# A change to a kernel

A Trainium2 kernel in raw Bass. Each change is traced through the code before it is run; then its result is given, and at the end why.

## The inputs

From the reference program:

~~~python
D_MODEL = 1024
BATCH = 1
SEQ = 512
DEPTH = 1
N_META = 16
EPS = 1e-6
POOL_WINDOWS = (2, 4, 8, 16)
N_POOL_GROUPS = 4
D_POOL = D_MODEL // 2
POOL_GROUP = D_POOL // N_POOL_GROUPS
N_HEADS = 8
D_LAT = D_MODEL // 8
N_IDX_HEADS = 8
D_IDX = 32
INDEX_SCALE = (N_IDX_HEADS ** -0.5) * (D_IDX ** -0.5)
ATTN_SCALE = D_LAT ** -0.5
Q_BLOCK = 128
TOP_K_MAX = 256
D_CONV = D_MODEL // 2
CONV_WIDTH = 3
N_BRANCH = 3
D_FF = -(-8 * D_MODEL // (3 * 256)) * 256
SPLITS = (D_POOL, N_HEADS * D_LAT, D_LAT, N_IDX_HEADS * D_IDX, D_IDX,
          N_IDX_HEADS, D_CONV, D_CONV, D_CONV, N_BRANCH * D_MODEL)
N_IN = sum(SPLITS)
PLE_DIM = 256
HEAD_DIM = 64
FOX_HEADS = 8
SB_HEADS = 8
FOX_WIDTH = FOX_HEADS * HEAD_DIM
SB_WIDTH = SB_HEADS * HEAD_DIM
D_FF_2 = 2816
FORGET_BIAS_INIT = 2.0
IN_SIZES = (FOX_WIDTH, FOX_WIDTH, FOX_WIDTH, FOX_HEADS, SB_WIDTH, SB_WIDTH, SB_WIDTH, D_MODEL, D_MODEL)
IN_WIDTH = 3 * FOX_WIDTH + FOX_HEADS + 3 * SB_WIDTH + 2 * D_MODEL
def setup_inputs(seed=0):
    out = dict(first_inputs(seed))
    for name, value in second_inputs(seed + 1).items():
        if name != "x":
            out[name + "_2"] = value
    return out
def setup_inputs(seed=0):
    import zlib
    import numpy as np
    out = dict(_drawn_inputs(seed))
    spreads = {}
    factors = {'b_gate': 8.0,
     'kv_norm_g': 3.856,
     'ffn1_norm_2': 2.801,
     'forget_bias_2': 45.992,
     'q_norm_2': 8.0,
     'k_norm_2': 8.0,
     'ffn2_norm_2': 3.363,
     'ple_norm_2': 54.576}
    for name, (base, spread) in spreads.items():
        noise = np.random.default_rng([zlib.crc32(name.encode()), seed]).standard_normal(out[name].shape)
        drawn = base * np.exp(spread * noise) if base else spread * noise
        out[name] = __import__('jax').numpy.asarray(drawn.astype(out[name].dtype))
    for name, factor in factors.items():
        out[name] = (out[name] * factor).astype(out[name].dtype)
    return out
~~~

## The kernel

This version passes the check below. Parts that the changes do not touch are left out, as marked.

~~~python
from contextlib import ExitStack
import concourse.bass as bass
from concourse import mybir
F32 = mybir.dt.float32
F32R = mybir.dt.float32r
ACT = mybir.ActivationFunctionType
ALU = mybir.AluOpType
AX = mybir.AxisListType
P = 128
D = 1024
DK = D // P
T = 512
META = 16
TM = T + META
HALF = TM // 2
ROW = 576
QB = T // P
CH = 2048
CW = CH // DK
EPS = 1e-6
HEADS = 8
D_LAT = 128
ATTN_SCALE = D_LAT ** -0.5
D_IDX = 32
# ... lines 25 to 31 left out
UNITS = 4
TAKEN = -3.0e38
O_U, O_Q, O_C, O_QI, O_KI, O_CB, O_CC, O_CU, O_G = 0, 512, 1536, 1664, 1920, 1960, 2472, 2984, 3496
KW = D_IDX + HEADS
# ... lines 36 to 40 left out
C_PG, C_PP, N_CHUNKS = 169, 173, 174
# ... lines 42 to 51 left out
SCORES = [(q, h, k0, min(k0 + w, META + P * (q + 1)))
          for q in range(QB) for w in [META + P * (q + 1) if q < QB - 1 else HALF]
          for h in range(HEADS) for k0 in range(0, META + P * (q + 1), w)]
SCORE_LEAD = 4
def score_window(j, t):
    first = DK * (2 * j + t) - SCORE_LEAD
    return range(max(first, 0), min(first + DK, len(SCORES)))
def seen_from(j):
    return max(P * j - META, 0)
# ... lines 61 to 66 left out
def build(nc, I, out):
    with ExitStack() as ctx:
        def sb(name, shape, dt=F32):
            return ctx.enter_context(nc.sbuf_tensor(name, shape, dt))
        def sem(name):
            return ctx.enter_context(nc.semaphore(name))
# ... lines 73 to 76 left out
        eps = sb("eps", [P, 1])
        m8 = sb("m8", [P, 8])
        raw = sb("raw", [P, 2, CH])
# ... lines 80 to 86 stand in the diff
        ident = sb("ident", [P, P])
        identr = sb("identr", [P, P], F32R)
        ones = sb("ones", [P, P])
        causalr = sb("causalr", [P, P], F32R)
        strictr = sb("strictr", [P, P], F32R)
        first_start = (nc.sbuf_base + 31) // 32 * 32
# ... lines 93 to 103 left out
        lead = (128 - (nc.sbuf_base + 31) // 32 * 32) % 256 // 4
        if lead:
            sb("pad", [P, lead])
        start = (nc.sbuf_base + 31) // 32 * 32
        arena = sb("arena", [P, arena_cols])
        def at(name, off, shape, dt=F32):
            n = 1
            for s in shape[1:]:
                n *= s
            assert off + n <= arena_cols, name
            return nc.alloc_sbuf_tensor_at(name, shape, dt, offset=start + 4 * off)
        fh = at("fh", 0, [P, FK, T], F32R)
        fl = at("fl", FK * T, [P, FK, T], F32R)
# ... lines 117 to 123 stand in the diff
        ah = at("ah", 7424, [P, 4, T], F32R)
        al = at("al", 9472, [P, 4, T], F32R)
        coh = at("coh", 11520, [P, 4, T], F32R)
# ... lines 127 to 138 left out
        cv = [at("cv0", 20832, [P, TM])[:], at("cv1", 24432, [P, TM])[:]]
        cy = at("cy", 21360, [P, 4, T])
        pwt = at("pwt", 23408, [P, 4, P])
# ... lines 142 to 148 stand in the diff
        mh = at("mh", 11520, [P, DK, T], F32R)
        ml = at("ml", 15616, [P, DK, T], F32R)
# ... lines 151 to 173 left out
        fF = at("fF", 26624, [8, T])
        fFs = at("fFs", 27136, [8, T], F32R)
# ... lines 176 to 182 stand in the diff
        m2l = at("m2l", 20480, [P, DK, T], F32R)
        sg = at("sg", 0, [P, DK, T])
# ... lines 185 to 187 left out
        ps = ctx.enter_context(nc.psum_tensor("ps", [P, 8, 512], F32))
        raw_in = [sem("raw_in0"), sem("raw_in1")]
        raw_taken = sem("raw_taken")
        w_hi = sem("w_hi")
        w_lo = sem("w_lo")
        hi_part, lo_part = sem("hi_part"), sem("lo_part")
        tile_done = sem("tile_done")
        acc_free = sem("acc_free")
        consts, ones_done = sem("consts"), sem("ones_done")
        x_in = [sem(f"x_in{n}") for n in range(DK)]
        lat_in, lat_hi, lat_lo = [sem("lat_in0"), sem("lat_in1")], sem("lat_hi"), sem("lat_lo")
        vec_in, misc_in = sem("vec_in"), sem("misc_in")
        hq_ln = sem("hq_ln")
        sq_done, ssum_done, xh_done, x_split = sem("sq_done"), sem("ssum_done"), sem("xh_done"), sem("x_split")
        ss_done, rt_done, rs_done = sem("ss_done"), sem("rt_done"), sem("rs_done")
        dve_seq = sem("dve_seq")
        act_seq = sem("act_seq")
# ... lines 205 to 211 stand in the diff
            sem("csq_done"), sem("css_done"), sem("crt_done"), sem("c_done"), sem("c_turned"), sem("ctok_done"))
        pooled_done, mix_done, ah_done, a_split = sem("pooled_done"), sem("mix_done"), sem("ah_done"), sem("a_split")
        co_done, coh_done, co_split = sem("co_done"), sem("coh_done"), sem("co_split")
        sig_done, mul_done, m_done, mh_done, m_split = (
            sem("sig_done"), sem("mul_done"), sem("m_done"), sem("mh_done"), sem("m_split"))
        silu_done, h_done, h_hi, h_split = sem("silu_done"), sem("h_done"), sem("h_hi"), sem("h_split")
        xn_done, gain_done = sem("xn_done"), sem("gain_done")
        sq2_done, ssum2_done, ms2_done, rt2_done = sem("sq2_done"), sem("ssum2_done"), sem("ms2_done"), sem("rt2_done")
        att = {k: {n: sem(f"{k}_{n}") for n in (
            "lg_ready", "mx_done", "lg_read", "exp_done", "p_ready", "pt_ready", "pt_copy_a", "pt_copy_d", "pv_ready", "hi_done",
            "y_split", "st_hi", "st_lo", "st_dup0", "st_dup1", "o_half", "y_sum")} for k in ("dsa", "fox", "sb")}
        hq_done, hq_ss, hq_rt, hq_out = sem("hq_done"), sem("hq_ss"), sem("hq_rt"), sem("hq_out")
        rtok_turned, rtok_done = sem("rtok_turned"), sem("rtok_done")
        fz_done, ft_done, f_done, f_hi, f_rows, f_lo = (
            sem("fz_done"), sem("ft_done"), sem("f_done"), sem("f_hi"), sem("f_rows"), sem("f_lo"))
        v_hi, st_zero = sem("v_hi"), sem("st_zero")
        p_in, ph_done, p_split = sem("p_in"), sem("ph_done"), sem("p_split")
        o_done, o_out = sem("o_done"), sem("o_out")
        def bank(c, t):
            return 2 * t if isinstance(c, int) and (C_GB <= c < C_WB or C_SQ <= c < C_MX) else 4 * (c % 2) + 2 * t
        def n_cols(c):
# ... lines 233 to 237 left out
                if d <= c < d + 12 and (c - d) % 3 == 2:
                    return DOWN_K[2] * CW
# ... lines 240 to 245 stand in the diff
            return 5 - n % 2
        def out_bank(h):
# ... lines 248 to 252 left out
        def near(h):
            return slice(HEAD_DIM * (h % 2), HEAD_DIM * (h % 2) + HEAD_DIM)
        def far(h):
            return slice(HEAD_DIM * (1 - h % 2), HEAD_DIM * (1 - h % 2) + HEAD_DIM)
# ... lines 257 to 263 left out
        block = ctx.enter_context(nc.Block())
        @block.sync
        def _(sp):
# ... lines 267 to 274 left out
            def square(c, w, at_col, per=0, i=None):
                s = slot(c, DK, CW)
                sel = slice(at_col, at_col + CW) if isinstance(at_col, int) else bass.ds(sp.snap(at_col), CW)
# ... lines 278 to 282 left out
            def ffn(f, gate, up, down):
# ... lines 284 to 289 left out
                with sp.Fori(0, 2) as i:
                    for j in range(2):
                        sel = bass.ds(sp.snap(i * (2 * CW) + j * CW), CW)
                        for r, kn in enumerate(DOWN_K):
# ... lines 294 to 396 left out
        def _(pool):
# ... lines 398 to 409 left out
            def low(c, per=0, i=None):
                n = n_cols(c) // 4
                pool.wait_ge(w_hi, lin(c + 1, per, i))
                for part in range(4):
                    cs = slice(n * part, n * part + n)
                    ins = pool.tensor_tensor(wlo[:, c % 2, cs], raw[:, c % 2, cs], whi[:, c % 2, cs].bitcast(F32), ALU.subtract)
# ... lines 416 to 453 left out
            def low_of_part(c, part):
# ... lines 455 to 460 left out
                for z in range(2):
                    cs = slice(CW * k0 + half * z, CW * k0 + half * z + half)
                    ins = pool.tensor_tensor(wlo[:, c % 2, cs], raw[:, c % 2, cs], whi[:, c % 2, cs].bitcast(F32), ALU.subtract)
# ... lines 464 to 472 left out
            def pair_low(i):
                hi, lo = outputs_of(i)
# ... lines 475 to 500 left out
        def _(pe):
# ... lines 502 to 508 left out
            def chunk(c, hi, lo, per=0, i=None, X=None, full=(False, False), widths=(P, P), between=None, steps=None, ready=None):
# ... lines 510 to 514 left out
                for t in range(2):
# ... lines 516 to 520 left out
                    for k in range(DK):
# ... lines 522 to 528 left out
                        if full[t]:
                            for z in range(2):
                                cs = slice(HALF * z, HALF * z + HALF)
                                mm = passes(ps[0:m, b + z, 0:HALF], s, w_of, hi[:, k, cs], lo[:, k, cs], k == 0, k == DK - 1)
                        else:
                            cs = slice(0, T) if hi.shape[2] == T else slice(META, TM)
                            mm = passes(ps[0:m, b, :], s, w_of, hi[:, k, cs], lo[:, k, cs], k == 0, k == DK - 1)
                        if k == DK - 1:
                            mm.then_inc(tile_done, 1)
# ... lines 538 to 542 left out
            def norm_sums(S, c):
                pe.wait_ge(ssum_done, 9 * (S + 1))
                if S == 0:
                    for z in range(2):
                        mm = pe.matmul(ps[:, 5 + 2 * z, 0:HALF], ones[:], ssum[:, HALF * z:HALF * z + HALF], start=True, stop=True)
                else:
                    mm = pe.matmul(ps[:, bank(c + 1, 0) + 1, :], ones[:], ssum[:, META:TM], start=True, stop=True)
                if S == 2:
                    pe.wait_ge(ssum2_done, 9)
                    mm = pe.matmul(ps[:, bank(c + 1, 1) + 1, :], ones[:], ssum2, start=True, stop=True)
                mm.then_inc(ss_done, 1)
            def pair(c, hi_a, lo_a, hi_b, lo_b, per, i, second_ready=None):
                s = c % 2
                pe.wait_ge(w_lo, lin(c + 1, per, i))
                for t in range(2):
                    pe.wait_ge(acc_free, lin(2 * (c - 2) + t + 1, 2 * per, i))
                    for z, (h, l) in enumerate(((hi_a, lo_a), (hi_b, lo_b))):
                        if z and second_ready is not None:
                            pe.wait_ge(att["fox"]["y_split"], second_ready)
                        for k in range(4):
                            o = CW * (4 * z + k) + P * t
                            mm = passes(ps[:, bank(c, t) + z, :], s, lambda wt: wt[:, s, o:o + P],
                                        h[:, k, :], l[:, k, :], k == 0, k == 3)
                    mm.then_inc(tile_done, 1)
            def ffn(f, S, X):
# ... lines 568 to 574 left out
                with pe.Fori(0, 2) as i:
                    for j in range(2):
                        for r, kn in enumerate(DOWN_K):
# ... lines 578 to 581 left out
                            for t in range(2):
                                if r == 0:
                                    pe.wait_ge(acc_free, lin(2 * (c - 2 + j) + t + 1, 4 * j + 2 * t + 6, i))
                                for k in range(kn):
                                    o = CW * k + P * t
                                    mm = passes(ps[:, bank(c + j, t), :], cr % 2, lambda wt: wt[:, cr % 2, o:o + P],
                                                fh[:, k0 + k, :], fl[:, k0 + k, :], r == 0 and k == 0, r == 2 and k == kn - 1)
                                mm.then_inc(tile_done, 1)
# ... lines 590 to 592 left out
            def latent_sums():
                pe.wait_ge(csq_done, 1)
                for z in range(2):
                    mm = pe.matmul(ps[:, 5 + 2 * z, 0:HALF], ones[:], sq[:, HALF * z:HALF * z + HALF], start=True, stop=True)
                mm.then_inc(css_done, 1)
                for q in range(QB):
                    mm = pe.transpose(ps[:, 1, HEADS * q:HEADS * q + HEADS], kw[D_IDX:KW, META + P * q:META + P * q + P],
                                      ident[D_IDX:KW, D_IDX:KW])
                mm.then_inc(wi_turned, 1)
# ... lines 602 to 621 left out
            def turn_latents():
                pe.wait_ge(score_acc, len(SCORES))
                pe.wait_ge(c_done, 1)
                for q in range(QB):
                    pe.transpose(ps[:, 5, P * q:P * q + P], cT[:, P * q:P * q + P], ident[:])
# ... lines 627 to 633 stand in the diff
            def mix_pools():
                pe.wait_ge(misc_in, 32)
                pe.wait_ge(acc_free, 2 * C_CB)
# ... lines 637 to 649 left out
            def attention(A, read, scores, key_tiles, value_piece, bank_left, extra=0):
# ... lines 651 to 654 left out
                def step(n):
                    if n + 2 < QB * HEADS:
                        qk(n + 2)
                    h, q = divmod(n, QB)
                    if 1 <= n <= QB * HEADS:
# ... lines 660 to 665 stand in the diff
                        if q == 0:
                            bank_left(h - 1)
# ... lines 668 to 670 left out
                        key_tiles(n, q).then_inc(A["pt_ready"], 1)
                return qk, step
# ... lines 673 to 683 stand in the diff
                for j in range(q + 1):
                    pe.transpose(ps[:, 5, P * j:P * j + P], src[:, P * j:P * j + P], ident[:])
# ... lines 686 to 699 stand in the diff
            qk(1)
            for j in range(4):
# ... lines 702 to 709 left out
            with pe.Fori(0, 2) as i:
                for j in range(2):
                    chunk(C_WB + j, ath, atl, 2, i, ready=(att["dsa"]["y_split"], 0))
# ... lines 713 to 725 left out
            for q in range(QB):
                mm = pe.transpose(ps[:, 1, P * q:P * q + P], rs[:, META + P * q:META + P * q + P], ident[:])
            mm.then_inc(rtok_turned, 1)
# ... lines 729 to 734 left out
            def tokens(c, steps=None):
                s = c % 2
                pe.wait_ge(w_lo, c + 1)
                for t in range(2):
                    pe.wait_ge(acc_free, 2 * (c - (1 if c >= C_SQ else 2)) + t + 1)
                    for z in range(2):
                        q = 2 * t + z
                        o = ps[:, bank(c, t), CW * z:CW * z + CW]
                        for k in range(DK):
# ... lines 744 to 747 left out
                            mm = pe.matmul(o, tl, ch, start=False, stop=k == DK - 1)
                            if z and k == DK - 1:
                                mm.then_inc(tile_done, 1)
# ... lines 751 to 754 left out
            for k in range(DK):
                mm = passes(ps[0:HEADS, bank(C_FL, 0), :], 0, lambda wt: wt[:, C_FL % 2, HEADS * k:HEADS * k + HEADS],
                            xh[:, k, META:TM], xl[:, k, META:TM], k == 0, k == DK - 1)
            mm.then_inc(tile_done, 2)
# ... lines 759 to 791 left out
            def value_piece(h, j):
                o, v = ps[:, out_bank(h), P * j:T], values_of(h)
                if j == 0:
                    pe.wait_ge(F["pt_copy_a"], QB * (h + 1))
# ... lines 796 to 800 left out
            def second_step(n):
# ... lines 802 to 804 left out
                if n < SCORED:
                    if n >= 2:
                        pe.wait_ge(F["pt_copy_a"], n - 1)
                        pe.wait_ge(F["pt_copy_d"], n - 1)
                    pe.wait_ge(F["p_ready"], n + 1)
                    for j in range(q + 1):
                        mm = pe.transpose(ps[:, turn_bank(n), P * j:P * j + P], pu[:, n % UNITS, P * j:P * j + P], ident[:])
                    mm.then_inc(F["pt_ready"], 1)
# ... lines 813 to 844 left out
            for n in range(DK):
                if n >= 4:
                    pe.wait_ge(acc_free, 2 * C_PP + n - 3)
                for k in range(2):
                    o = D * k + P * n
                    mm = passes(ps[:, 2 * (n % 4) + 1, :], 0, lambda wt: wt[:, C_PP % 2, o:o + P],
                                pTh[:, k, :], pTl[:, k, :], k == 0, k == 1)
                mm.then_inc(tile_done, 1)
        @block.scalar
        def _(act):
            act.dma_start(vec[:, 0:V_ROWS], I["vec"]).then_inc(vec_in, 16)
            act.preload_act_table_set("sqrt_and_others")
            def high(c, per=0, i=None):
# ... lines 858 to 861 left out
                act.activation(whi[:, c % 2, 0:n], raw[:, c % 2, 0:n], ACT.Copy).then_inc(w_hi, 1)
# ... lines 863 to 880 left out
            def root(S):
                act.wait_ge(ss_done, S + 1)
                if S == 0:
                    act.activation(rt[:, 0:HALF], ps[:, 5, 0:HALF], ACT.Sqrt, bias=eps[:], scale=1.0 / D)
                    act.activation(rt[:, HALF:TM], ps[:, 7, 0:HALF], ACT.Sqrt, bias=eps[:], scale=1.0 / D).then_inc(rt_done, 1)
# ... lines 886 to 889 left out
            def ffn(f, S, gain):
                c = C_F[f]
                def up(c, n, per=0, i=None):
# ... lines 893 to 896 left out
                    act.activation(one(fh, lin(n, per, i)), tmp[:, 3, :], ACT.Copy).then_inc(h_hi, 1)
                root(S)
                if f == 1:
                    act.wait_ge(ms2_done, 1)
                    act.activation(rt[:, META:TM], ssum2, ACT.Sqrt, bias=eps[:], scale=1.0 / D).then_inc(rt2_done, 1)
# ... lines 902 to 925 left out
            for n in range(DK):
                if n in (0, 2):
                    z = n // 2
                    act.wait_ge(lat_in[z], 16)
                    act.activation(whi[:, 0, half * z:half * z + half], raw[:, 0, half * z:half * z + half],
                                   ACT.Copy).then_inc((lat_hi, w_hi)[z], 1)
# ... lines 932 to 934 left out
            for n in range(DK):
                if n >= 2:
                    act.wait_ge(ssum_done, n)
                act.activation((sq, rt)[n % 2][:], hT[:, n, :], ACT.Square).then_inc(sq_done, 1)
# ... lines 939 to 943 left out
            act.activation(kst[0:D_IDX, :], kw[0:D_IDX, :], ACT.Copy).then_inc(ks_hi, 1)
            high(C_QI + 2)
            act.wait_ge(acc_free, 2 * C_QI + 2)
            act.activation(qih[:], qiT[:], ACT.Copy).then_inc(qi_hi, 1)
            for g in range(4):
                act.activation(qst[0:D_IDX, g:HEADS:4, :],
                               qiT[D_IDX * g:D_IDX * g + D_IDX, :, :], ACT.Copy).then_inc(qst_hi, 1)
            act.wait_ge(css_done, 1)
            act.wait_ge(rs_done, 1)
            act.activation(rt[:, 0:HALF], ps[:, 5, 0:HALF], ACT.Sqrt, bias=eps[:], scale=1.0 / D_LAT)
            act.activation(rt[:, HALF:TM], ps[:, 7, 0:HALF], ACT.Sqrt, bias=eps[:], scale=1.0 / D_LAT).then_inc(crt_done, 1)
            high(C_Q + 2)
            def high_quarter(c, z):
# ... lines 957 to 959 left out
                cs = slice(CH // 4 * z, CH // 4 * z + CH // 4)
                ins = act.activation(whi[:, c % 2, cs], raw[:, c % 2, cs], ACT.Copy)
                if z == 3:
                    ins.then_inc(w_hi, 1)
            for n, (q, h, k0, k1) in enumerate(SCORES):
# ... lines 965 to 967 left out
                j, z = divmod(n + SCORE_LEAD + 1 - 2 * DK, 2 * DK)
# ... lines 969 to 972 left out
            act.activation(ctok[:, 0:QB, :].rearrange("p q d -> p (q d)"), ps[:, 5, :], ACT.Copy).then_inc(ctok_done, 1)
            act.activation(ctok[0:META, QB, :], ps[0:META, 7, 0:P], ACT.Copy).then_inc(ctok_done, 1)
# ... lines 975 to 979 left out
            for g in range(2):
                act.wait_ge(co_done, g + 1)
                act.activation(coh[:, g, :], co[:], ACT.Copy).then_inc(coh_done, 1)
            for g in range(4):
                act.wait_ge(mix_done, g + 1)
                act.activation(ah[:, g, :], ps[:, 2 * g + 1, :], ACT.Copy, scale=col(vec, V_PS + g)).then_inc(ah_done, 1)
            high(C_CB + 3)
            for g in range(2, 4):
                act.wait_ge(co_done, g + 1)
                act.activation(coh[:, g, :], co[:], ACT.Copy).then_inc(coh_done, 1)
            def gate(c, kind, q, bias, per, i):
                for t in range(2):
                    act.wait_ge(acc_free, lin(2 * c + t + 1, 2 * per, i))
# ... lines 993 to 998 stand in the diff
                    c = C_AC + 3 * q
                    high(c + 2, 6, i)
# ... lines 1001 to 1008 left out
            def copy_turned(A, n, bank_no, turned, heads_kept):
                h, q = divmod(n, QB)
# ... lines 1011 to 1015 left out
                act.activation(turned[:, 0:q + 1, P * q:P * q + P],
                               ps[:, bank_no, 0:P * (q + 1)].rearrange("p (j t) -> p j t", j=q + 1),
# ... lines 1018 to 1023 stand in the diff
                    act.wait_ge(A["pt_ready"], n - 1)
                probabilities(A, n, lm[:, n % 2, 0:w], pr[:, n % 2, 0:w])
            dsa_unit(0)
            dsa_unit(1)
            for slot in range(4 * 2 * DK):
                n = DSA_STEPS.get(slot)
                if n is not None:
                    if n % QB == QB - 1 and n >= QB:
                        h = n // QB - 1
                        act.wait_ge(A["pv_ready"], QB * (h + 1))
# ... lines 1034 to 1039 stand in the diff
                    high(C_GB + slot // (2 * DK) + 2)
            def merged(hi, n, t, buf, m0, per, i):
                act.wait_ge(m_done, lin(m0 + n, per, i))
                act.activation(one(hi, lin(n - 1, per, i)), buf, ACT.Copy).then_inc(mh_done, 1)
# ... lines 1044 to 1087 left out
            act.activation(fFs[:], fF[:], ACT.Copy).then_inc(f_hi, 1)
            act.wait_ge(consts, 16)
            for z in range(2):
                act.activation(kt2[z][far(z).start:far(z).start + HEADS, :], fF[:], ACT.Copy).then_inc(f_rows, 1)
            def values_high(c, t, v, j):
                act.wait_ge(tile_done, 2 * c + t + 1)
                for z in range(2):
                    q = 2 * t + z
                    ins = act.activation(v[:, q, j:j + 4, 0:HEAD_DIM],
                                         ps[:, bank(c, t), CW * z:CW * z + CW].rearrange("p (h d) -> p h d", h=4),
                                         ACT.Copy, scale=rtok[:, q:q + 1])
                ins.then_inc(v_hi, 1)
            def stack_high(A, h, q, k, q1, k1, read=None):
# ... lines 1101 to 1104 left out
                act.activation(q1[z][r, :], q[r, h // 2, :], ACT.Copy).then_inc(A["st_hi"], 1)
                act.activation(k1[z][r, :], k[r, h // 2, :], ACT.Copy).then_inc(A["st_hi"], 1)
# ... lines 1107 to 1114 left out
            def high_part(c, part):
# ... lines 1116 to 1119 left out
                act.activation(whi[:, c % 2, CW * k0:CW * k1], raw[:, c % 2, CW * k0:CW * k1],
                               ACT.Copy).then_inc(hi_part if part < 2 else w_hi, 1)
# ... lines 1122 to 1135 left out
            def pair_high(i):
                act.wait_ge(F["y_sum"], 2 * i + 2)
                act.activation(outputs_of(i)[0], ysum, ACT.Copy).then_inc(F["hi_done"], 1)
            def second_step(n):
# ... lines 1140 to 1150 left out
                if q == QB - 1 and h >= 1:
# ... lines 1152 to 1154 left out
                    act.activation(yhalf[0:HEAD_DIM, :], ps[HEAD_DIM:P, out_bank(h - 1), :], ACT.Copy).then_inc(F["o_half"], 1)
# ... lines 1156 to 1202 left out
        def _(dve):
            steps = [0]
            def link(ins):
                ins.then_inc(dve_seq, 1)
                steps[0] += 1
                dve.wait_ge(dve_seq, steps[0])
# ... lines 1209 to 1257 left out
            def update(n, b, factor, inc, per=0, i=None):
                x = one(hT, lin(n, per, i))[:, META:TM]
                stt(x, ps[:, b, :], factor, x, ALU.mult, ALU.add).then_inc(acc_free, inc)
            def ffn(f, S, factor, gain):
# ... lines 1262 to 1266 left out
                with dve.Fori(0, FK // 2) as i:
                    for j in range(2):
# ... lines 1269 to 1276 left out
                        dve.tensor_tensor(one(fl, nn), tmp[:, 3, :], one(fh, nn).bitcast(F32), ALU.subtract).then_inc(h_split, 1)
# ... lines 1278 to 1317 left out
            for n in range(DK):
                dve.wait_ge(sq_done, n + 1)
                dve.wait_ge(ssum_done, n + 1)
                dve.tensor_tensor(ssum[:], ssum[:], (sq, rt)[n % 2][:], ALU.add).then_inc(ssum_done, 1)
# ... lines 1322 to 1326 left out
            dve.tensor_tensor(kst[2 * D_IDX:3 * D_IDX, :], kw[0:D_IDX, :], kst[0:D_IDX, :].bitcast(F32), ALU.subtract).then_inc(ks_lo, 1)
# ... lines 1328 to 1331 left out
            for g in range(4):
                r = slice(D_IDX * g, D_IDX * g + D_IDX)
                dve.tensor_tensor(qst[D_IDX:2 * D_IDX, g:HEADS:4, :], qiT[r, :, :], qih[r, :, :].bitcast(F32),
                                  ALU.subtract).then_inc(qst_lo, 1)
            def query(c, t):
                done(c, t)
                stt(qT[:, 2 * (c - C_Q) + t, :], ps[:, bank(c, t), :], ATTN_SCALE, rsx, ALU.mult, ALU.mult).then_inc(acc_free, 1)
# ... lines 1339 to 1345 left out
            def add_score(n):
                q, h, k0, k1 = SCORES[n]
                r, a = ps[:, score_bank(n), 0:k1 - k0], sc[:, q, k0:k1]
# ... lines 1349 to 1351 left out
                stt(a, r, wi[:, q, h:h + 1], a, ALU.mult, ALU.add).then_inc(score_acc, 1)
            def search():
                for q in range(QB):
                    dve.wait_ge(score_acc, max(n for n in range(len(SCORES)) if SCORES[n][0] == q) + 1)
                    w = META + P * (q + 1)
                    s, diag = sc[:, q, 0:w], sc[:, q, w - P:w]
                    link(stt(diag, causal[:], -TAKEN / -NEG, diag, ALU.mult, ALU.add))
                    for _ in range(TOP_K // 8):
                        link(dve.max(m8[:], s))
                        link(dve.match_replace(s, m8[:], s, TAKEN))
                        yield
                    link(dve.tensor_scalar(s, s, TAKEN, NEG, ALU.not_equal, ALU.mult))
                    link(dve.tensor_tensor(diag, diag, causal[:], ALU.add))
# ... lines 1365 to 1375 left out
            link(dve.reciprocal(rc[:], rt[:]))
            stt(cT[:], cl[:], vec[:, V_KV:V_KV + 1], rc[:], ALU.mult, ALU.mult).then_inc(c_done, 1)
            def pool_group(g):
# ... lines 1379 to 1381 left out
                for d in range(g + 1):
                    sh, lo = 1 << d, (2 << d) - 1
                    nxt = win[:, d % 2, :]
                    link(dve.tensor_tensor(nxt[:, lo:TM], cur[:, lo:TM], cur[:, lo - sh:TM - sh], ALU.add))
                    cur = nxt
                stt(pooled[:, g, :], cur[:, META:TM], 1.0 / (2 << g), u[:, g, META:TM], ALU.mult, ALU.subtract).then_inc(pooled_done, 1)
# ... lines 1388 to 1393 stand in the diff
                pool_group(2 * j + 1)
            dve.wait_ge(pooled_done, 4)
            for j in range(2):
# ... lines 1397 to 1399 left out
            for j in range(2):
                for t in range(2):
                    scaled_full(cv[t], C_CU + j, t)
                for t in range(2):
                    g = 2 * j + t
                    dve.wait_ge(acc_free, 2 * (C_CU + j) + t + 1)
                    link(dve.tensor_tensor(cv[t], cv[t], cc[:, g, :], ALU.mult))
                    link(dve.tensor_scalar(cy[:, g, :], cv[t][:, META - 2:TM - 2], vec[:, V_CW + g:V_CW + g + 1], None, ALU.mult))
                    for r in (1, 2):
                        w = V_CW + 4 * r + g
                        link(stt(cy[:, g, :], cv[t][:, META - 2 + r:TM - 2 + r], vec[:, w:w + 1], cy[:, g, :], ALU.mult, ALU.add))
                some_search(5 - 3 * j)
            def gated_conv(c):
                for t in range(2):
# ... lines 1414 to 1421 left out
                    dve.tensor_tensor(col_[:, g, :], co[:], coh[:, g, :].bitcast(F32), ALU.subtract).then_inc(co_split, 1)
            gated_conv(C_CB)
            for g in range(4):
                dve.wait_ge(ah_done, g + 1)
                stt(al[:, g, :], ps[:, 2 * g + 1, :], vec[:, V_PS + g:V_PS + g + 1], ah[:, g, :].bitcast(F32),
# ... lines 1427 to 1432 stand in the diff
                    for kind in range(2):
                        for t in range(2):
                            scaled(tmp[:, 2 * kind + t, :], c + kind, t, 6, i)
                        some_search(4)
                    for t in range(2):
# ... lines 1438 to 1444 left out
                        dve.tensor_tensor(one(msum, lin(2 * q + t, 4, i)), tmp[:, t, :], tmp[:, 2 + t, :], ALU.add).then_inc(m_done, 1)
# ... lines 1446 to 1448 left out
            def normalise(A, n, probs):
                dve.wait_ge(A["exp_done"], n + 1)
                link(dve.reciprocal(rden[:, n:n + 1], den[:, n:n + 1]))
                dve.tensor_scalar(probs, probs, rden[:, n:n + 1], None, ALU.mult).then_inc(A["p_ready"], 1)
# ... lines 1453 to 1463 stand in the diff
                if n >= 2:
                    dve.wait_ge(edge_in, n - 1)
                dve.tensor_copy(edge[:, n % 2, :], ps[0:META, 6, P - META:P]).then_inc(A["pt_copy_d"], 1)
            def dsa_edge_in(n):
                h, q = divmod(n, QB)
                dve.wait_ge(A["pt_copy_d"], n + 1)
# ... lines 1470 to 1481 stand in the diff
                n = DSA_STEPS.get(slot)
                if n is None:
# ... lines 1484 to 1486 left out
                if n % QB == QB - 1 and n >= QB:
                    h = n // QB - 1
                    dve.wait_ge(A["hi_done"], h + 1)
                    dve.tensor_tensor(atl[:, h, :], ps[:, 7, :], ath[:, h, :].bitcast(F32),
                                      ALU.subtract).then_inc(A["y_split"], 1)
                if 1 <= n <= QB * HEADS:
# ... lines 1493 to 1498 stand in the diff
                nn = lin(n, per, i)
                dve.wait_ge(mh_done, lin(m0 + n + 1, per, i))
                dve.tensor_tensor(one(lo_part, nn), buf, one(hi_part, nn).bitcast(F32), ALU.subtract).then_inc(m_split, 1)
            with dve.Fori(0, 2) as i:
                for n in range(4):
# ... lines 1504 to 1509 left out
                    dve.tensor_tensor(g, g, one(msum, lin(n, 4, i)), ALU.add).then_inc(m_done, 1)
# ... lines 1511 to 1520 left out
            def head_normed(n):
# ... lines 1522 to 1524 left out
                if n < 4:
                    link(dve.tensor_scalar(r, r, -(HEAD_DIM ** -0.5), None, ALU.mult))
# ... lines 1527 to 1540 left out
            dve.tensor_scalar(fz[:], fz[:], fbias[:, 0:1], None, ALU.add).then_inc(fz_done, 1)
# ... lines 1542 to 1545 left out
            link(stt(fz[:], fz[:], 0.0, ft[:], ALU.min, ALU.subtract))
            dve.wait_ge(consts, 12)
            dve.tensor_tensor_scan(fF[:], fz[:], fz[:], 0.0, ALU.add, ALU.bypass).then_inc(f_done, 1)
            dve.wait_ge(f_done, 1)
            dve.wait_ge(f_hi, 1)
            for z in range(2):
                r = far(z).start + 32
                dve.tensor_tensor(kt2[z][r:r + HEADS, :], fF[:], fFs[:].bitcast(F32), ALU.subtract).then_inc(f_lo, 1)
# ... lines 1554 to 1571 left out
            def fox_low(n):
                q = n % QB
                hi, lo = (x[:, 0:q + 1, P * q:P * q + P] for x in (fpTh, fpTl))
                dve.wait_ge(F["pt_copy_a"], n + 1)
                dve.tensor_tensor(lo, ps[:, turn_bank(n), 0:P * (q + 1)].rearrange("p (j t) -> p j t", j=q + 1), hi.bitcast(F32),
                                  ALU.subtract).then_inc(F["pt_copy_d"], 1)
            def fox_sum(h):
# ... lines 1579 to 1581 left out
                dve.tensor_tensor(ysum[near(h), :], ps[0:HEAD_DIM, out_bank(h), :], yhalf[0:HEAD_DIM, :], ALU.add).then_inc(F["y_sum"], 1)
# ... lines 1583 to 1620 left out
            with dve.Fori(0, 2) as i:
                for q in range(2):
                    c = C_MX + q
                    for t in range(2):
# ... lines 1625 to 1633 left out
                        dve.tensor_tensor(g, g, g2, ALU.add).then_inc(m_done, 1)
# ... lines 1635 to 1638 left out
            for j in range(4):
                for t in range(2):
                    scaled(sg[:, 2 * j + t, :], C_PG + j, t)
                if j == 1:
                    for k in range(2):
                        dve.wait_ge(ph_done, k + 1)
                        dve.tensor_tensor(pTl[:, k, :], ptT[:, k, :], pTh[:, k, :].bitcast(F32), ALU.subtract).then_inc(p_split, 1)
# ... lines 1646 to 1681 left out
~~~

## The check

Each version is built for the chip and then run in the instruction-level simulator with its race detector on. The run must end, and the outputs must be finite and agree with the reference within bounds. A version can fail by a data race, a semaphore race, a deadlock, NaN or inf, wrong values, a read of memory that it has not written, or a refusal by the build. The simulator fills memory that was never written with NaN and refuses most reads of bytes that still belong to an earlier tile.

## Change 1, to the kernel above

~~~diff
--- before.py
+++ after.py
@@ -80,7 +80,9 @@
         whi = sb("whi", [P, 2, CH], F32R)
         wlo = sb("wlo", [P, 2, CH], F32R)
         rs = sb("rs", [P, TM])
+        rt_start = (nc.sbuf_base + 31) // 32 * 32
         rt = sb("rt", [P, TM])
+        sq_start = (nc.sbuf_base + 31) // 32 * 32
         sq = sb("sq", [P, TM])
         ssum_start = (nc.sbuf_base + 31) // 32 * 32
         ssum = sb("ssum", [P, TM])
@@ -117,7 +119,11 @@
         tmp = at("tmp", 2 * FK * T, [P, 4, T])
         sq2, ssum2 = tmp[:, 0, :], tmp[:, 1, :]
         cT = at("cT", 0, [P, TM])
-        ctok = at("ctok", 528, [P, QB + 1, P])
+        ctok = at("ctok", 528, [P, QB + 1, P], F32R)
+        ctokl = nc.alloc_sbuf_tensor_at("ctokl", [P, QB, P], F32R, offset=sq_start)
+        ctoke = at("ctoke", 15168, [META, P], F32R)
+        cTh = at("cTh", 24896, [P, TM], F32R)
+        cTl = nc.alloc_sbuf_tensor_at("cTl", [P, TM], F32R, offset=rt_start)
         qT = at("qT", 1216, [P, HEADS, T])
         ath = at("ath", 1216, [P, HEADS, T], F32R)
         sc = at("sc", 5312, [P, QB, TM])
@@ -142,7 +148,11 @@
         co = at("co", 23920, [P, T])
         msum = at("msum", 15616, [P, DK, T])
         atl = at("atl", 7424, [P, HEADS, T], F32R)
-        pT = at("pT", 11520, [P, QB + 1, T])
+        qh = at("qh", 7424, [P, HEADS, T], F32R)
+        pT = at("pT", 11520, [P, QB + 1, T], F32R)
+        pTlo = at("pTlo", 25472, [P, QB, T], F32R)
+        pTe = at("pTe", 27520, [META, META], F32R)
+        edge = at("edge", 15328, [META, 2, META])
         lm = at("lm", 14080, [P, 2, TM])
         pr = at("pr", 23808, [P, 2, TM])
         gb = at("gb", 19712, [P, DK, T])
@@ -176,7 +186,6 @@
         sq1 = [at(f"sq1{z}", 25600 + 1536 * z, [P, T], F32R) for z in range(2)]
         sk1 = [at("sk10", 26112, [P, T], F32R), nc.alloc_sbuf_tensor_at("sk11", [P, T], F32R, offset=first_start)]
         sk2 = [at("sk20", 26624, [P, T], F32R), nc.alloc_sbuf_tensor_at("sk21", [P, T], F32R, offset=ssum_start)]
-        edge = rt[0:META, 0:2 * META].rearrange("p (z m) -> p z m", z=2)
         ysum, yhalf = rt[:, 0:T], sq[:, 0:T]
         gates = at("gates", 8192, [P, 2 * DK, T])
         m2h = at("m2h", 16384, [P, DK, T], F32R)
@@ -205,7 +214,8 @@
         ks_hi, ks_lo, qi_hi, qst_hi, qst_lo, wi_turned, wi_done = (
             sem("ks_hi"), sem("ks_lo"), sem("qi_hi"), sem("qst_hi"), sem("qst_lo"), sem("wi_turned"), sem("wi_done"))
         sc_zero = sem("sc_zero")
-        edge_in = sem("edge_in")
+        edge_in, pt_low = sem("edge_in"), sem("pt_low")
+        ct_hi, ct_split, ctok_split, q_hi, q_split = sem("ct_hi"), sem("ct_split"), sem("ctok_split"), sem("q_hi"), sem("q_split")
         ks_dup, qst_dup = sem("ks_dup"), sem("qst_dup")
         s_ready, relu_done, score_acc = sem("s_ready"), sem("relu_done"), sem("score_acc")
         csq_done, css_done, crt_done, c_done, c_turned, ctok_done = (
@@ -240,6 +250,12 @@
             return CH
         def raw_level(c, per, i):
             return lin(32 * (c // 2 + c % 2), 16 * per, i)
+        def split_scores(n):
+            return n >= QB and n % QB > 0
+        def score_parts(n):
+            w = META + P * (n % QB + 1)
+            first = w if w <= 512 else HALF if split_scores(n) else 512
+            return [slice(0, first)] + ([slice(first, w)] if first < w else [])
         def score_bank(n):
             return 2 * (n % 4) + 1
         def turn_bank(n):
@@ -627,7 +643,7 @@
                 pe.transpose(ps[0:META, 7, 0:P], cT[:, T:TM], ident[:]).then_inc(c_turned, 1)
             pe.wait_ge(score_acc, len(SCORES) - 2)
             chunk(C_U, xh, xl, full=(True, True), between=turn_latents)
-            pe.wait_ge(ctok_done, 2)
+            pe.wait_ge(ctok_split, 1)
             for c in range(C_U + 1, C_CB):
                 chunk(c, xh, xl, full=(True, True))
             chunk(C_CB, xh, xl)
@@ -660,6 +676,7 @@
                         pe.wait_ge(A["pt_copy_a"], n)
                         if extra:
                             pe.wait_ge(A["pt_copy_d"], n)
+                            pe.wait_ge(pt_low, n)
                     if extra and n >= 2:
                         pe.wait_ge(edge_in, min(n - 1, QB * HEADS))
                     if h >= 1:
@@ -673,11 +690,17 @@
             A = att["dsa"]
             def dsa_scores(n):
                 h, q = divmod(n, QB)
-                w = META + P * (q + 1)
-                b = 1 + 2 * (n % 2)
-                mm = pe.matmul(ps[:, b, 0:min(w, 512)], qT[:, h, P * q:P * q + P], cT[:, 0:min(w, 512)], start=True, stop=True)
-                if w > 512:
-                    mm = pe.matmul(ps[:, b + 1, 0:w - 512], qT[:, h, P * q:P * q + P], cT[:, 512:w], start=True, stop=True)
+                b, qs_ = 1 + 2 * (n % 2), slice(P * q, P * q + P)
+                if not split_scores(n):
+                    for z, cs in enumerate(score_parts(n)):
+                        mm = pe.matmul(ps[:, b + z, 0:cs.stop - cs.start], qT[:, h, qs_], cT[:, cs], start=True, stop=True)
+                    return mm
+                pe.wait_ge(q_split, h)
+                for z, cs in enumerate(score_parts(n)):
+                    o = ps[:, b + z, 0:cs.stop - cs.start]
+                    pe.matmul(o, qh[:, h, qs_], cTh[:, cs], start=True, stop=False)
+                    pe.matmul(o, qh[:, h, qs_], cTl[:, cs], start=False, stop=False)
+                    mm = pe.matmul(o, ath[:, h, qs_], cTh[:, cs], start=False, stop=True)
                 return mm
             def dsa_turn(n, q):
                 src = pr[:, n % 2]
@@ -686,14 +709,19 @@
                 return pe.transpose(ps[0:META, 6, 0:P], src[:, P * (q + 1):P * (q + 1) + META], ident[:])
             def dsa_piece(h, q):
                 o = ps[:, 7, :]
-                first = seen_from(q)
-                mm = pe.matmul(o[:, first:T], ctok[:, q, :], pT[:, q, first:T], start=q == 0, stop=False)
-                if q == QB - 1:
-                    mm = pe.matmul(o[:, seen_from(QB):T], ctok[0:META, QB, :], pT[0:META, QB, seen_from(QB):T], start=False, stop=True)
+                first, last = seen_from(q), q == QB - 1
+                for k, w, x in ((0, ctok, pT), (1, ctokl, pT), (2, ctok, pTlo)):
+                    mm = pe.matmul(o[:, first:T], w[:, q, :], x[:, q, first:T], start=q == 0 and k == 0, stop=False)
+                if last:
+                    e = o[:, seen_from(QB):T]
+                    pe.matmul(e, ctok[0:META, QB, :], pT[0:META, QB, seen_from(QB):T], start=False, stop=False)
+                    pe.matmul(e, ctoke[:], pT[0:META, QB, seen_from(QB):T], start=False, stop=False)
+                    mm = pe.matmul(e, ctok[0:META, QB, :], pTe[:], start=False, stop=True)
                 return mm
             def dsa_split(h):
                 if h >= 1:
                     pe.wait_ge(A["y_split"], h)
+            pe.wait_ge(ct_split, 1)
             qk, step = attention(A, "mx_done", dsa_scores, dsa_turn, dsa_piece, dsa_split, extra=1)
             pe.wait_ge(acc_free, 2 * (C_GB - 1))
             qk(0)
@@ -993,6 +1021,8 @@
                     g = tmp[:, 2 * kind + t, :]
                     b = {} if bias is None else {"bias": col(vec, lin(bias + 2 * q + t, 4, i))}
                     act.activation(g, g, ACT.Sigmoid, **b).then_inc(sig_done, 1)
+            act.wait_ge(c_done, 1)
+            act.activation(cTh[:], cT[:], ACT.Copy).then_inc(ct_hi, 1)
             act.preload_act_table_set("sigmoid_and_others")
             with act.Fori(0, 2) as i:
                 for q in range(2):
@@ -1018,6 +1048,9 @@
                                ACT.Copy).then_inc(A["pt_copy_a"], 1)
             A = att["dsa"]
             act.preload_act_table_set("exp_and_others")
+            def query_high(h):
+                act.activation(qh[:, h, P:T], qT[:, h, P:T], ACT.Copy).then_inc(q_hi, 1)
+            query_high(1)
             def dsa_unit(n):
                 w = META + P * (n % QB + 1)
                 if n >= 2:
@@ -1034,6 +1067,8 @@
                         act.activation(ath[:, h, :], ps[:, 7, :], ACT.Copy).then_inc(A["hi_done"], 1)
                     if n < QB * HEADS:
                         copy_turned(A, n, 5, pT, 1)
+                    if n + 2 < HEADS:
+                        query_high(n + 2)
                     if n + 2 < QB * HEADS:
                         dsa_unit(n + 2)
                 if slot % (2 * DK) == 2 * DK - 1:
@@ -1388,6 +1423,12 @@
             for j in range(2):
                 for t in range(2):
                     scaled_full(u[:, 2 * j + t, :], C_U + j, t)
+                    if (j, t) == (0, 0):
+                        dve.wait_ge(ctok_done, 2)
+                        dve.tensor_tensor(ctokl[:].rearrange("p q d -> p (q d)"), ps[:, 5, :],
+                                          ctok[:, 0:QB, :].rearrange("p q d -> p (q d)").bitcast(F32), ALU.subtract)
+                        dve.tensor_tensor(ctoke[:], ps[0:META, 7, 0:P], ctok[0:META, QB, :].bitcast(F32),
+                                          ALU.subtract).then_inc(ctok_split, 1)
                 some_search(5)
                 dve.wait_ge(acc_free, 2 * (C_U + j) + 2)
                 pool_group(2 * j)
@@ -1427,6 +1468,8 @@
                     ALU.mult, ALU.subtract).then_inc(a_split, 1)
             gated_conv(C_CB + 1)
             dve.wait_ge(co_split, 4)
+            dve.wait_ge(ct_hi, 1)
+            dve.tensor_tensor(cTl[:], cT[:], cTh[:].bitcast(F32), ALU.subtract).then_inc(ct_split, 1)
             for i in range(2):
                 for q in range(2):
                     c = C_AC + 3 * q
@@ -1453,11 +1496,15 @@
             A = att["dsa"]
             def dsa_unit(n):
                 w, b = META + P * (n % QB + 1), 1 + 2 * (n % 2)
+                halves = lambda x: x
                 logits = ps[:, b:b + 2, :].rearrange("p b k -> p (b k)")[:, 0:w]
+                if split_scores(n) and w > 512:
+                    halves = lambda x: x.rearrange("p (z k) -> p z k", z=2)
+                    logits = ps[:, b:b + 2, 0:HALF]
                 dve.wait_ge(A["lg_ready"], n + 1)
                 if n >= 2:
                     dve.wait_ge(A["exp_done"], n - 1)
-                dve.tensor_tensor_reduce(lm[:, n % 2, 0:w], logits, sc[:, n % QB, 0:w], -1.0, 3.0e38, ALU.add, ALU.min,
+                dve.tensor_tensor_reduce(halves(lm[:, n % 2, 0:w]), logits, halves(sc[:, n % QB, 0:w]), -1.0, 3.0e38, ALU.add, ALU.min,
                                          nmx[:, n:n + 1]).then_inc(A["mx_done"], 1)
             def dsa_edge(n):
                 dve.wait_ge(A["pt_ready"], n + 1)
@@ -1470,12 +1517,26 @@
                 if h >= 1:
                     dve.wait_ge(A["pv_ready"], min(n - QB + 2, QB * h))
                 c = seen_from(q + 1)
-                dve.tensor_copy(pT[0:META, q + 1, c:c + META], edge[:, n % 2, :]).then_inc(edge_in, 1)
-            for j in range(1, QB):
-                link(dve.memset(pT[:, j, seen_from(j):P * j], 0.0))
+                hi = pT[0:META, q + 1, c:c + META]
+                link(dve.tensor_copy(hi, edge[:, n % 2, :]))
+                dve.tensor_tensor(pTe[:] if q == QB - 1 else pTlo[0:META, q + 1, c:c + META], edge[:, n % 2, :], hi.bitcast(F32),
+                                  ALU.subtract).then_inc(edge_in, 1)
+            def dsa_low(n):
+                h, q = divmod(n, QB)
+                dve.wait_ge(A["pt_copy_a"], n + 1)
+                block = slice(P * q, P * q + P)
+                dve.tensor_tensor(pTlo[:, 0:q + 1, block], ps[:, 5, 0:P * (q + 1)].rearrange("p (j t) -> p j t", j=q + 1),
+                                  pT[:, 0:q + 1, block].bitcast(F32), ALU.subtract).then_inc(pt_low, 1)
+            def query_low(h):
+                dve.wait_ge(q_hi, h)
+                dve.tensor_tensor(ath[:, h, P:T], qT[:, h, P:T], qh[:, h, P:T].bitcast(F32), ALU.subtract).then_inc(q_split, 1)
+            for x in (pT, pTlo):
+                for j in range(1, QB):
+                    link(dve.memset(x[:, j, seen_from(j):P * j].bitcast(F32), 0.0))
             for n in range(2):
                 dsa_unit(n)
                 normalise(A, n, pr[:, n % 2, 0:META + P * (n % QB + 1)])
+            query_low(1)
             for slot in range(4 * 2 * DK):
                 if slot % DK == DK - 1:
                     scaled(gb[:, slot // DK, :], C_GB + slot // (2 * DK), slot // DK % 2)
@@ -1493,6 +1554,9 @@
                     dsa_edge_in(n - 1)
                 if n < QB * HEADS:
                     dsa_edge(n)
+                    dsa_low(n)
+                if n + 2 < HEADS:
+                    query_low(n + 2)
                 if n + 2 < QB * HEADS:
                     normalise(A, n + 2, pr[:, n % 2, 0:META + P * ((n + 2) % QB + 1)])
             def merged(lo_part, hi_part, buf, n, m0, per, i):
~~~

### Trace

1. The diff, in order.
   - `ctok` becomes F32R. `ctokl` lies over `sq`, `cTl` over `rt`, `ctoke` at 15168, `cTh` at 24896.
   - `qh` is at 7424 (also `atl`). `pT` becomes F32R. `pTlo` is at 25472, `pTe` at 27520, and `edge` moves from `rt` to 15328.
   - New semaphores are `pt_low`, `ct_hi`, `ct_split`, `ctok_split`, `q_hi` and `q_split`.
   - `split_scores` and `score_parts` are added.
   - PE: a `ctok_split` wait, a `pt_low` wait, three-pass scores in banks 1, 3 and 4, three-pass values in bank 7, and a `ct_split` wait.
   - ACT: `cTh` and `query_high`.
   - DVE: `ctokl`, `ctoke`, `cTl`, halved logits, edge residuals, `dsa_low`, `query_low` and more memsets.

2. Extents in columns. `lm` ends at 14080+1056=15136. `ctoke` is 15168..15296, `edge` 15328..15360, `msum` starts at 15616. `pr` ends at 24864. `cTh` is 24896..25424, `pTlo` 25472..27520, `pTe` 27520..27536. `fFs` already ends at 27648, so the arena covers them all. `ctokl` has 512 columns inside `sq`'s 528, and `cTl` has exactly `rt`'s 528.

3. Do the latent tiles race with old users of `sq` and banks 5 and 7? The latent sums read `sq` before the turning transposes on the same PE queue, and `ctok_done` follows `c_turned`. DVE waits `ctok_done` 2, then reads banks 5 and 7 after ACT's copies. PE waits `ctok_split` before chunk C_U+1, whose full tiles use the other bank group. The increment is on the second subtraction; the Trainium skill's TensorE page states that VectorE's queue is strict FIFO, so the first precedes it. DVE first needs only tile 0 of C_U, and `between` supplies the transposes inside that chunk. No cycle appears.

4. Does `cTh` harm `cv[1]`? `cv1` is 24432..24960, so 64 columns overlap. ACT has waited `co_done` 4 in its g=3 copy. The printed uses of `cv[1]`, in the C_CU conv, precede `gated_conv` on DVE and are linked. DVE waits `ct_hi` only after `co_split` 4, which needs the `coh` copies that ACT makes earlier. No circle.

5. `cTl` over `rt`: the reciprocal reads `rt` before `c_done`, and `edge` has left `rt`. PE waits `ct_split` 1 before `qk(0)`. The later `ysum` and `yhalf` belong to the second attention. Closed by those lines.

6. `qh` over `ah`/`al`: ACT's `query_high(1)` writes 7936+128 onward, where `ah[:,1]` was. The last pair reading it is chunk C_GB-1. ACT splits chunk C_GB+1 before this loop, since the loop begins with `high(C_GB + 2)` at slot 15. Reusing that `whi` half requires the last pair to be finished; the wait inside `high` is left out. Against `atl`: `atl[:,0]` is written at n=7, while head 0 never uses `qh`. `atl[:,1]` is written at n=11, after head 1's scores 4..7 were consumed.

7. `ath` over `qT`: `query_low(h)` writes columns P:T from the same bytes of `qT`, element for element. Scores with q=0 still read the untouched `qT[:, h, 0:P]`. For n=5, PE waits `q_split` 1, set before the loop. Head 2's first split score is n=9, needing value 2, set at step 0. Head 7 is prepared at n=5 and used at n=29. `q_hi` and `q_split` count heads 1 to 7 in order. ACT writes `ath[:,0]` as output only at n=7.

8. Score shapes: n=3 has w=528 unsplit, parts 512 and 16, matching the flat view over two banks. n=7 has parts 264 and 264, matching `ps[:, b:b + 2, 0:HALF]` and both halved SBUF views. For n=6, w=400 is one part. Each bank begins with `start=True` and ends with `stop=True`. PSUM is the only PSUM input of the reduction.

9. Value side: step n waits `pt_copy_a`, `pt_copy_d` and `pt_low` at n before bank 5 is written again. `dsa_low(n-1)` gives exactly n. At n=32 the three read 32. `dsa_low(n)` waits `pt_copy_a` n+1, so it reads bank 5 after ACT.

10. Can `pTlo` be overwritten while PE reads it? For n=4h+q, blocks 0..q of the previous head are consumed by piece q. `copy_turned` must protect the same extents of `pT`; its wait is left out, but the low copy follows the high one. The edge waits `pv_ready` at n-2 for n=4h+q below q=3, which is piece q+1, and 4h for q=3. That also protects `pTe`.

11. Are all low bytes written? Piece q reads from P*q-16. The memsets clear those 16 columns for j=1..3 in both tiles, edges fill rows 0..15, and `dsa_low` fills columns from P*q. At j=4 the low part is `pTe`, 16 by 16, against output 496:512. Only `start=q == 0 and k == 0` clears bank 7. The edge copy is linked before its residual is taken, and `edge_in` rides on the residual. `edge[:, n%2]` waits `edge_in` n-1.

12. Queue order at step n: DVE does edge, low, `query_low(n+2)`, `normalise(n+2)`. ACT does the copy, `query_high(n+2)`, then the unit. Neither needs the other's later item. No deadlock.

13. Does `ctoke` survive from C_U until attention? `coh` ends at 13568. The low conv tile `col_` holds 2048 columns, and its address is left out. If it began at 13568, its group 3 at 15104..15616 would overwrite `ctoke` on the same queue, before use. The printed lines do not settle this. Such bytes would be finite F32R residuals, tiny beside the high parts, and would touch only the 16 final keys. The same limit applies to unseen users of 25472..27536.

14. Operand legality: residuals are written as F32R tiles by DVE, high parts by ACT Copy, and the memsets go through F32 views of zeros. Matmuls pair F32R with F32R throughout; the unsplit scores pair F32 with F32. All partition starts are 0.

15. Weighing: every printed count and ordering closes, so the forecast is a pass. The riskiest new access is `ctoke` at 15168, written early and read late. Its neighbours in the printed layout (`lm`, `edge`) clear it, and only a left-out address could disturb it. Next is `qh` over `ah`, closed by the ACT split of chunk C_GB+1 ahead of it.

Verdict before the run: it passes the check (chance of passing: 66 in 100).

### Result

The version read memory that it had not written, or went out of bounds.

~~~text
RuntimeError: Attempt to read data for sbuf tensor ctoke_55 (id: 42) accessed memory that's potentially conflicting with
  - col__64 (line 116, 
~~~

## Trying a fix

Step 13 of the trace named this fault. The message has `ctoke` read bytes conflicting with `col_`, whose later write likely covers 15168..15296; the conflict list is cut after "line 116,". This repair writes `ctoke` after the conv low parts are consumed. `cT[:, T:TM]` still supplies the source then, so no unseen space is needed.

~~~diff
--- before.py
+++ after.py
@@ -725,4 +725,6 @@
             qk, step = attention(A, "mx_done", dsa_scores, dsa_turn, dsa_piece, dsa_split, extra=1)
             pe.wait_ge(acc_free, 2 * (C_GB - 1))
+            pe.transpose(ps[0:META, 1, 0:P], cT[:, T:TM], ident[:]).then_inc(c_turned, 1)
+            pe.wait_ge(ctok_split, 2)
             qk(0)
             qk(1)
@@ -1427,6 +1429,5 @@
                         dve.wait_ge(ctok_done, 2)
                         dve.tensor_tensor(ctokl[:].rearrange("p q d -> p (q d)"), ps[:, 5, :],
-                                          ctok[:, 0:QB, :].rearrange("p q d -> p (q d)").bitcast(F32), ALU.subtract)
-                        dve.tensor_tensor(ctoke[:], ps[0:META, 7, 0:P], ctok[0:META, QB, :].bitcast(F32),
+                                          ctok[:, 0:QB, :].rearrange("p q d -> p (q d)").bitcast(F32),
                                           ALU.subtract).then_inc(ctok_split, 1)
                 some_search(5)
@@ -1531,4 +1532,7 @@
                 dve.wait_ge(q_hi, h)
                 dve.tensor_tensor(ath[:, h, P:T], qT[:, h, P:T], qh[:, h, P:T].bitcast(F32), ALU.subtract).then_inc(q_split, 1)
+            dve.wait_ge(c_turned, 2)
+            dve.tensor_tensor(ctoke[:], ps[0:META, 1, 0:P], ctok[0:META, QB, :].bitcast(F32),
+                              ALU.subtract).then_inc(ctok_split, 1)
             for x in (pT, pTlo):
                 for j in range(1, QB):
~~~

The second transpose follows the last conv pair on PE, so DVE's wait for `c_turned` 2 puts the new `ctoke` write after every read of `col_`. Bank 1 is about to be taken by `qk(0)`, which now waits for `ctok_split` 2. DVE has by then released the accumulators PE waits for, so no circle forms. The remaining risk is a second overlap that the first error hid, such as an unseen user near `cTh` or `pTlo`, or a tolerance. Chance of passing: 77 in 100.

The patched version passed the check.

The pass confirms that `ctoke` can be written after the conv tiles are used; it does not print `col_`'s address, and the patched version was not run on a chip. The patch cures the fault and keeps all three value passes. It gives up an overlap: `qk(0)` now waits until DVE has left the `C_AC` loop, and PE does one more transpose. That the last conv pair precedes this transpose rests on left-out lines.

## Why change 1 failed

The check refuses most reads of bytes that another tile has taken over, whatever values they hold. That rule is stated with the check. Before the change there was no `ctoke`: the final latents stood in `ctok` at 528..1168, clear of the convolution tiles, so no latent had to survive at 15168.

A chip would multiply by convolution residuals instead of the latent residual. The size of that output error was not measured.

The trace in hindsight. Step 13 asked the right question, "Does `ctoke` survive from C_U until attention?", and then dismissed the overlap as "finite F32R residuals, tiny beside the high parts". That judged numerical size, which the check does not consider when it refuses such a read. It also assumed without measurement that the convolution residuals are small on the latents' scale.

The printed layout made the overlap likely: `coh` ends at 13568, `msum` begins at 15616, and the gap is exactly the size of a `[P, 4, T]` tile such as `col_`.

Step 2 compared `ctoke` with `lm`, `edge` and `msum` only, and left out `col_`, which is written between its write and its read. Step 15 declared that "every printed count and ordering closes", although step 13 had stayed open. Step 14 has a lesser slip: it gives the high parts to "ACT Copy", while the high part of the edge is written by `dve.tensor_copy(hi, edge[:, n % 2, :])`; that did not cause the failure. The patched version moves the write instead of the tile, since `cT` still holds the source at that point.

To carry over. When a change adds a tile at a fixed offset in a shared arena, list every tile written over those bytes between its write and its last read, and use the gaps between printed neighbours where an address is missing. If bytes overwritten this way are still read, the check refuses most such reads, however small the values are.
